# A change to a kernel

A Trainium2 kernel in raw Bass. Each change is traced through the code before it is run; then its result is given, and at the end why.

## The inputs

From the reference program:

~~~python
D_MODEL = 1024
BATCH = 1
SEQ = 256
DEPTH = 2
N_EVEN = (DEPTH + 1) // 2
N_ODD = DEPTH // 2
DN_ALPHA = (2.0 * DEPTH) ** 0.25
DN_BETA = (8.0 * DEPTH) ** -0.25
LN_EPS = 1e-5
NEG = -1e30
Q_BLOCK = 128
GM_WIDTH = D_MODEL // 2
GM_GROUPS = 4
GM_GROUP_DIM = GM_WIDTH // GM_GROUPS
GM_CHUNK = 128
MLA_HEADS = 8
MLA_NOPE = 64
MLA_ROPE = 32
MLA_V = 64
MLA_Q_RANK = D_MODEL // 4
MLA_KV_RANK = D_MODEL // 8
ROPE_BASE = 10000.0
AB_IN = 2 * GM_WIDTH + MLA_Q_RANK + MLA_KV_RANK + MLA_ROPE
AB_MIX = GM_WIDTH + MLA_HEADS * MLA_V
AB_SPLITS = (GM_WIDTH, 2 * GM_WIDTH, 2 * GM_WIDTH + MLA_Q_RANK,
             2 * GM_WIDTH + MLA_Q_RANK + MLA_KV_RANK)
NSA_HEADS = 16
NSA_GROUPS = 2
NSA_HPG = NSA_HEADS // NSA_GROUPS
NSA_DH = 64
NSA_CMP_LEN = 32
NSA_CMP_STRIDE = 16
NSA_CMP_HIDDEN = 256
NSA_SEL_LEN = 64
NSA_TOPK = 8
NSA_SEL_QBLOCK = 64
NSA_WINDOW = 512
NSA_BRANCHES = 3
NSA_KV = NSA_GROUPS * NSA_DH
C_MIX = NSA_HEADS * NSA_DH
NSA_FORCE = 1e4
MOE_GROUPS = 4
def setup_inputs(seed=0):
    out = dict(first_inputs(seed))
    for name, value in second_inputs(seed + 1).items():
        if name != "x":
            out[name + "_2"] = value
    return out
def setup_inputs(seed=0):
    import zlib
    import numpy as np
    out = dict(_drawn_inputs(seed))
    spreads = {}
    factors = {'ab_gm_ln_b': 7.038,
     'ab_mla_q_norm': 5.566,
     'ab_mla_kv_norm': 3.625,
     'c_cmp_pos': 3.972,
     'c_gate_b': 5.108,
     'moe_b_rg': 5.027,
     'moe_b_re': 5.488,
     'norm_mix_2': 7.652,
     'norm_ffn_2': 3.483,
     'attn_q_norm_2': 8.0,
     'attn_k_norm_2': 8.0,
     'moe_b_rg_2': 7.678,
     'moe_b_re_2': 6.547,
     'final_norm_2': 2.834}
    for name, (base, spread) in spreads.items():
        noise = np.random.default_rng([zlib.crc32(name.encode()), seed]).standard_normal(out[name].shape)
        drawn = base * np.exp(spread * noise) if base else spread * noise
        out[name] = __import__('jax').numpy.asarray(drawn.astype(out[name].dtype))
    for name, factor in factors.items():
        out[name] = (out[name] * factor).astype(out[name].dtype)
    return out
~~~

## The kernel

This version passes the check below. Parts that the changes do not touch are left out, as marked.

~~~python
from contextlib import ExitStack
import numpy as np
import concourse.bass as bass
from concourse import mybir
F32 = mybir.dt.float32
I32 = mybir.dt.int32
ALU = mybir.AluOpType
ACT = mybir.ActivationFunctionType
AX = mybir.AxisListType
P = 128
D = 1024
TOK = 256
TT = TOK // P
KC = D // P
# ... lines 15 to 17 left out
SLOT = 4096
# ... lines 19 to 22 left out
SIDE = P // CAP
# ... lines 24 to 32 left out
LN_EPS, RMS_EPS = 1e-5, 1e-6
CONSTS = 9
class Phase:
    def __init__(self, kind, layer, fn=0):
        self.kind, self.layer, self.fn = kind, layer, fn
        self.slot0 = 0
        self.moe = 0
        self.xt = 0
# ... lines 41 to 47 left out
def run_parts(fn, i):
    if fn == FN1:
        return [(i // 2, 2 * (i % 2), 0), (i // 2, 2 * (i % 2) + 1, 0)]
    half, w, pair = (i // 4, i // 2 % 2, i % 2) if i < 8 else ((i - 8) // 2, 2, i % 2)
# ... lines 52 to 54 left out
        self.slot, self.use, self.after = slot, use, after
def ring_places(plan):
    places = []
    last = {}
    uses = [0] * DEEP
    for ph in plan:
# ... lines 61 to 76 left out
def build_model(nc, a, out, plan):
    at = ring_places(plan)
    with ExitStack() as ctx:
        def sb(name, shape, dt=F32):
            return ctx.enter_context(nc.sbuf_tensor(name, shape, dt))
        def sem(name):
            return ctx.enter_context(nc.semaphore(name))
        ring = sb("ring", [P, RING, SLOT])
        X = sb("X", [P, TT, D])
        XT = sb("XT", [P, KC, TOK])
        HM = sb("HM", [P, TT, D])
        gain = sb("gain", [P, D])
        shift = sb("shift", [P, D])
# ... lines 90 to 96 stand in the diff
        work = sb("work", [P, 11248])
        wr = sb("wr", [P, KC, 4 + NE])
        br = sb("br", [4 + NE, 1])
        ident = sb("ident", [P, P])
        ones = sb("ones", [P, P])
        zeros = sb("zeros", [P, P])
        before = sb("before", [P, P])
# ... lines 104 to 107 left out
        stat = sb("stat", [P, 64])
# ... lines 109 to 111 left out
        acc = ctx.enter_context(nc.psum_tensor("acc", [P, TT, D], F32))
        pa = ctx.enter_context(nc.psum_tensor("pa", [P, 2, 512], F32))
        pb = ctx.enter_context(nc.psum_tensor("pb", [P, 2, 512], F32))
# ... lines 115 to 117 left out
        full = [sem(f"slot{i}_full") for i in range(DEEP)]
        freed = sem("slot_freed")
        h_ready = sem("h_ready")
        xt_ps = sem("xt_ps")
        xt_ready = sem("xt_ready")
# ... lines 123 to 129 left out
        var_ready = sem("var_ready")
# ... lines 131 to 136 left out
        S = {}
# ... lines 138 to 148 left out
        def slot(q):
            i = at[q].slot
            return ring[:, i, :] if i < RING else lent[i - RING]
        def slot_wait(eng, q):
            eng.wait_ge(full[at[q].slot], FILL * at[q].use)
# ... lines 154 to 160 left out
        def bc(v, shape):
            return v.to_broadcast(shape)
# ... lines 163 to 182 left out
        def input_wait(eng, ph, t=TT - 1):
# ... lines 184 to 188 left out
        def transpose_tensor(pe, src, ph=None):
# ... lines 190 to 199 left out
        def transpose_vector(dve, n, dst):
            dve.wait_ge(xt_ps, 2 * n + 2)
            nc.vector.tensor_copy(dst[:, :, P:TOK], by_chunk(pb)).then_inc(xt_ready, 1)
# ... lines 203 to 217 left out
        def pow_pool(pool, cols, eps=None):
            n = served.next()
            pool.wait_ge(var_ready, n)
            x = stat[:, cols]
            if eps is not None:
                nc.gpsimd.tensor_scalar(x, x, eps, None, ALU.add).then_inc(eps_added, 1)
                pool.wait_ge(eps_added, n)
            else:
                pool.sem_inc(eps_added, 1)
            nc.gpsimd.tensor_tensor(x, x, half[:, 0:cols.stop - cols.start], ALU.pow).then_inc(rstd_ready, 1)
        def tile_pows(pool, eps, between=None):
# ... lines 229 to 232 left out
        def rstd_wait(dve):
            dve.wait_ge(rstd_ready, awaited.next())
        def ln_vector(dve, ph, link, mixed=False):
# ... lines 236 to 254 left out
        def mod_of(i):
            return mod[:, i * D:(i + 1) * D]
        def square_scalar(act, x, col, to=junk, ready=var_ready):
# ... lines 258 to 260 left out
        def squares_scalar(act, first, to=junk):
# ... lines 262 to 372 left out
        def router_vector(dve, ph, link):
# ... lines 374 to 397 left out
            v.tensor_tensor(dif, l2, l1, ALU.subtract).then_inc(rexp_in, 1)
# ... lines 399 to 417 left out
            dve.sem_inc(extra_ready, 1)
        def whole_sync(sp, ph, g):
            names = moe_names(ph)
            for i in range(moe_slots(ph.fn)):
                q = ph.slot0 + g * moe_slots(ph.fn) + i
                if at[q].after is None and at[q].slot >= RING:
                    lent_wait(sp, ph, at[q].slot)
                w, j, half = run_parts(ph.fn, i)[0]
                src = names[w][g * SIDE + j:g * SIDE + j + 2].rearrange("j (h p r) f -> h p j (r f)", h=ph.fn // FN1, p=P)[half]
                slot_free(sp, q)
                sp.dma_start(slot(q).rearrange("p (j f) -> p j f", j=2), src).then_inc(full[at[q].slot], FILL)
        def lent_wait(sp, ph, i):
            mixer = plan[ph.i - 1]
            if i == DEEP - 1 and ph.fn == FN2:
# ... lines 432 to 440 stand in the diff
            n = moe_slots(ph.fn)
            n_down = ph.fn // P
            rows = SLOT // (2 * SIDE * ph.fn)
            for i in range(n):
                dst = slot_of(i)
                wait_free(i)
                if i < n - n_down:
                    for m, w in enumerate((gate, up)):
                        h = ph.fn // FN1
                        per = moe_slots(ph.fn) - n_down
                        src = w[ex].rearrange("j (h p c r) f -> h c p j (r f)", h=h, p=P, r=rows)[i * h // per, i % (per // h)]
                        sp.dma_start(dst[:, m * SLOT // 2:(m + 1) * SLOT // 2].rearrange("p (j f) -> p j f", j=SIDE), src).then_inc(fills(i), inc)
                else:
                    for m in range(2):
                        c = i - (n - n_down)
                        src = down[bass.ds(g * SIDE + m * 2, 2)].rearrange("j (h p c) f -> h c p j f", p=P, c=2)[c // 2, c % 2]
                        sp.dma_start(dst[:, m * SLOT // 2:(m + 1) * SLOT // 2].rearrange("p (j f) -> p j f", j=2), src).then_inc(fills(i), inc)
# ... lines 458 to 496 left out
        def round_tensor(pe, ph, r, t, wait_full, free, slot_of, whole=False):
# ... lines 498 to 624 left out
        def moe_other(eng, ph, body, last=False):
# ... lines 626 to 670 left out
        MODC = 6 * D // 512
# ... lines 672 to 676 left out
        c_mod = work[:, 9200:9200 + 2 * D]
        d_bank = acc[:, 0, 512:D]
        cond_ready, cond_silu = sem("cond_ready"), sem("cond_silu")
        part_copied, row_ps, row_copied, sel_ready = sem("part_copied"), sem("row_ps"), sem("row_copied"), sem("selectors_ready")
        work_free = sem("work_free")
        bias_loaded = sem("bias_loaded")
        rows_moved = [sem(f"rows_moved{i}") for i in range(2)]
        def rows_count(layer, n):
            done = 0
            for l in range(layer + 1):
                for m in range(n % 2, MODC if l < layer else n + 1, 2):
# ... lines 688 to 693 stand in the diff
            for n in range(MODC):
                q = ph.slot_mod + n
                dst = slot(q).rearrange("p (k c) -> p k c", k=KC)
                src = w[:, n * 512:(n + 1) * 512].rearrange("(k p) c -> p k c", p=P)
                slot_fill(sp, q, [(dst[:, 0:4, :], src[:, 0:4, :]), (dst[:, 4:8, :], src[:, 4:8, :])])
        def cond_vector(dve, layer):
            nc.vector.memset(d_cond, 0.0).then_inc(cond_ready, 1)
        def cond_scalar(act, ph, layer):
            act.wait_ge(cond_ready, layer + 1)
            nc.scalar.activation(d_cond[:, :, 0:2], raw[:, :].rearrange("p (c k) -> p k c", c=2), ACT.Silu).then_inc(cond_silu, 1)
        def between(block, ph, layer, early):
            def step(eng, i):
                n = early + i // 2
                if i % 2 and n < MODC:
                    block(eng, ph, layer, n, early)
            return step
        def block_tensor(pe, ph, layer, n, early):
            if n == 0:
                pe.wait_ge(cond_silu, layer + 1)
            else:
                pe.wait_ge(part_copied, MODC * layer + n)
            q = ph.slot_mod + n
            slot_wait(pe, q)
            w = slot(q).rearrange("p (k c) -> p k c", k=KC)
            for r in range(2):
                for j in range(SIDE):
                    k = SIDE * r + j
                    last = nc.tensor.matmul(d_bank[j * CAP:(j + 1) * CAP, :], d_cond[:, k, :], w[:, k, :], start=(r == 0), stop=(r == 1))
            last.then_inc(freed, 1)
        def block_scalar(act, ph, layer, n, early):
            act.wait_ge(freed, ph.slot_mod + n + 1)
            if n >= 2:
                act.wait_ge(rows_moved[n % 2], rows_count(layer, n - 2))
            nc.scalar.copy(d_part(n, early), d_bank).then_inc(part_copied, 1)
        def rows_pool(pool, layer, early):
            if layer:
                pool.wait_ge(row_ps, MODC + CTXC)
            pool.dma_start(mod_rows[64:64 + MODC, :], a["b_mod_2"][layer].rearrange("(n c) -> n c", c=512)).then_inc(bias_loaded, 16)
            for n in range(MODC):
                pool.wait_ge(part_copied, MODC * layer + n + 1)
                part = d_part(n, early)
                pool.dma_start(mod_rows[4 * n:4 * n + 4, :], part[0:P:CAP, :]).then_inc(rows_moved[n % 2], 16)
                if layer == 0 and n < CTXC:
                    pool.dma_start(mod_rows[48 + 4 * n:52 + 4 * n, :], part[1:P:CAP, :]).then_inc(rows_moved[n % 2], 16)
# ... lines 738 to 756 left out
        def mod_scalar(act, ph):
            act.wait_ge(work_free, ph.layer + 1)
            for lo, hi in ((0, N_SHIFT_SCALE), (N_SHIFT_SCALE, MODC + CTXC)):
                nc.scalar.copy(d_sel[:, lo:hi, :], bc(select[:, lo:hi].unsqueeze(2), [P, hi - lo, P])).then_inc(sel_ready, 1)
            if ph.layer == 0:
# ... lines 762 to 765 left out
                for t in range(TT):
                    nc.scalar.mul(g_cx[:, t, :], ctx_in[:, t, :], stat[:, 34 + t:35 + t]).then_inc(cx_normed, 1)
            for i, n in enumerate(mod_blocks(ph)):
# ... lines 769 to 771 left out
                dst = mod[:, n * 512:(n + 1) * 512] if n < MODC else c_mod[:, (n - MODC) * 512:(n - MODC + 1) * 512]
                nc.scalar.copy(dst, mod_bank(i)).then_inc(row_copied, 1)
# ... lines 774 to 777 left out
        def stream_sync(sp, w, q0, n, kk, width):
            for i in range(n):
                dst = slot(q0 + i)[:, 0:kk * width].rearrange("p (k c) -> p k c", k=kk)
                src = weights_of(w, slice(0, width), kk, i)
# ... lines 782 to 785 left out
        t_e = area.take(2, 2 * 512)
        t_m = area.take(2, 4)
        t_s = area.take(2, 4)
        s_done, s_masked, s_max, s_exp = sem("scores_done"), sem("scores_masked"), sem("scores_max"), sem("scores_exp")
        s_sumr, s_norm, s_pt, s_ptc, s_pv = sem("sum_inverse"), sem("weights_ready"), sem("weights_ps"), sem("weights_copied"), sem("values_done")
# ... lines 791 to 798 stand in the diff
            n0, n = ph.att0, ph.natt
            for i in range(n + 3):
                if i < n:
                    if i >= 2:
                        pe.wait_ge(s_exp, n0 + i - 1)
                    for dst, lhs, rhs in sp["scores"](i, s_banks(i)):
                        last = nc.tensor.matmul(dst, lhs, rhs, start=True, stop=True)
                    last.then_inc(s_done, 1)
                j = i - 2
                if 0 <= j < n:
                    pe.wait_ge(s_norm, n0 + j + 1)
                    if j >= 1:
                        pe.wait_ge(s_ptc, n0 + j)
                    for dst, src in sp["blocks"]:
                        last = nc.tensor.transpose(acc[:, 1, dst:dst + P], sp["e"][:, j % 2, src:src + P], ident[:, :])
                    last.then_inc(s_pt, 1)
                j = i - 3
# ... lines 816 to 823 stand in the diff
                if sp["extra"]:
                    sp["extra"](pe, i)
        def att_scalar(act, ph, sp):
            n0, n = ph.att0, ph.natt
            w = len(sp["blocks"]) * P
            for i in range(n + 3):
                if i < n:
                    act.wait_ge(s_max, n0 + i + 1)
                    if i >= 2:
                        act.wait_ge(s_pt, n0 + i - 1)
                    flat = s_banks(i)[:, :, :].rearrange("p a c -> p (a c)")
                    for lo, k, width in sp["rows"]:
                        for u in range(2):
                            c = slice(u * 512 + lo, u * 512 + lo + width)
                            last = nc.scalar.activation(sp["e"][:, i % 2, c], flat[:, c], ACT.Exp, bias=t_m[:, i % 2, k + u:k + u + 1],
                                                        accum_out=t_s[:, i % 2, k + u:k + u + 1])
                    last.then_inc(s_exp, 1)
                j = i - 2
                if 0 <= j < n:
                    act.wait_ge(s_pt, n0 + j + 1)
                    if j >= 2:
                        act.wait_ge(s_pv, n0 + j - 1)
                    nc.scalar.copy(sp["pt"][:, j % 2, 0:w], acc[:, 1, 0:w]).then_inc(s_ptc, 1)
# ... lines 847 to 853 stand in the diff
            n0, n = ph.att0, ph.natt
            v = nc.vector
            for i in range(n + 1):
# ... lines 857 to 871 left out
                if j >= 0:
                    dve.wait_ge(s_exp, n0 + j + 1)
                    sums = t_s[:, j % 2, 0:2 * len(sp["rows"])]
                    v.reciprocal(sums, sums).then_inc(s_sumr, 1)
                    dve.wait_ge(s_sumr, n0 + j + 1)
                    if sp["gate"]:
                        sums = sums.rearrange("p (t u) -> p t u", u=2)
                        v.tensor_tensor(sums, sums, sp["gate"](j), ALU.mult).then_inc(s_gated, 1)
                        dve.wait_ge(s_gated, j + 1)
                    for lo, k, width in sp["rows"]:
# ... lines 882 to 887 stand in the diff
                for c in range(KC):
                    if t == 0 and c % 4 == 0:
                        slot_wait(pe, q0 + c // 4)
                    w = slot(q0 + c // 4).rearrange("p (k c) -> p k c", k=4)[:, c % 4, :]
                    for h in range(2):
                        last = nc.tensor.matmul(acc[:, t, h * 512:(h + 1) * 512], XT[:, c, t * P:(t + 1) * P], w[:, h * 512:(h + 1) * 512],
                                                start=(c == 0), stop=(c == KC - 1))
                    if c == 3 and t == 1:
                        last.then_inc(freed, 1)
                if t == 0:
                    last.then_inc(mix_done, 1)
            last.then_inc(freed, 1)
            pe.wait_ge(freed, q0 + 2)
            pe.sem_inc(mix_done, 1)
        NH, HD, NKV = 16, 64, 4
# ... lines 903 to 905 left out
        g_k = work[:, 0:2048].rearrange("p (t j u e) -> p t j u e", t=4, j=NKV, u=2)
        g_hct = area.take(KC, TOK)
        g_q = g_hct
        g_v = area.take(4, NKV * HD)
        g_tmp = area.take(D)
        area.at = 8480
        g_root = area.take(48)
        g_turn = area.take(TT, 2, 2, 2, HD // 2)
        g_rope = rope[:, :].rearrange("p (t s a e) -> p t s a e", t=TT, s=2, a=2)
# ... lines 915 to 1020 stand in the diff
                    for u in range(2):
# ... lines 1022 to 1080 stand in the diff
        f_copied = [sem(f"dft_copied{i}") for i in range(2)]
        def fourier_sync(sp, ph):
            stream_sync(sp, a["fourier_w_o_2"][0], ph.slot0, 2, 4, D)
        def ahead_pool(pool, ph):
            if plan[ph.i + 1].layer == 0:
                pool.wait_ge(phase_done, ph.i)
# ... lines 1087 to 1093 stand in the diff
            cx = stat[:, 34:34 + TT]
            nc.gpsimd.tensor_scalar(cx, cx, RMS_EPS, None, ALU.add).then_inc(cx_rstd, 1)
            pool.wait_ge(cx_rstd, 1)
            nc.gpsimd.tensor_tensor(cx, cx, half[:, 0:TT], ALU.pow).then_inc(cx_rstd, 1)
# ... lines 1098 to 1100 left out
        def fourier_tensor(pe, ph):
            input_wait(pe, ph)
            pe.wait_ge(f_loaded, 16)
# ... lines 1104 to 1120 left out
        def fourier_scalar(act, ph):
            for c in range(1, KC, 2):
# ... lines 1123 to 1125 left out
                nc.scalar.mul(f_a[:, c, TOK:], ps[:, TOK:], -1.0).then_inc(f_copied[1], 1)
            act.wait_ge(f_done, 1)
            nc.scalar.copy(XT[:, 0:4, :], acc[:, 0, :].rearrange("p (k c) -> p k c", c=TOK)).then_inc(s_out, 1)
# ... lines 1129 to 1142 left out
        NM, NOPE, ROPE, MV = 8, 64, 32, 64
        HQ = NOPE + ROPE
        GW = D // 2
        NGM = GW // P
# ... lines 1147 to 1193 left out
        def ab_spec():
            def scores(i, banks):
                for t in range(TT):
                    for u in range(2):
                        w = (t + 1) * P
                        yield banks[:, u, t * P:t * P + w], b_qt[:, 2 * i + u, t * P:(t + 1) * P], b_kt[:, 2 * i + u, 0:w]
            def values(i, weights):
                for t in range(TT):
                    for u in range(2):
# ... lines 1203 to 1209 stand in the diff
            stream_sync(sp, a["ab_w_o"][0], ph.slot0 + 4, 2, 4, D)
        def ab_pool(pool, ph):
            pool.wait_ge(consts, CONSTS)
            nc.gpsimd.memset(b_qt[HQ:P, :, :], 0.0).then_inc(pad_cleared, 1)
# ... lines 1214 to 1222 left out
        def ab_tensor(pe, ph):
            transpose_tensor(pe, X, ph)
            pe.wait_ge(xt_ready, 2 * (ph.xt + 1))
            for k in range(KC):
                q = ph.slot0 + k // 2
                if k % 2 == 0:
                    slot_wait(pe, q)
                w = slot(q)[:, 0:2 * AB_IN].rearrange("p (k c) -> p k c", k=2)[:, k % 2, :]
                fl = dict(start=(k == 0), stop=(k == KC - 1), skip_group_check=True)
# ... lines 1232 to 1234 left out
                for t in range(TT):
                    lat = XT[:, k, t * P:(t + 1) * P]
                    nc.tensor.matmul(acc[:, t, 0:GW], lat, w[:, GW:2 * GW], **fl)
                    last = nc.tensor.matmul(acc[:, t, 512:512 + LAT], lat, w[:, 2 * GW:AB_IN], **fl)
                if k % 2:
                    last.then_inc(freed, 1)
# ... lines 1241 to 1367 left out
            def rotate(dst1, dst2, x1, x2, cos, sin, u1, u2):
                link(v.tensor_tensor(u1, x1, sin, ALU.mult))
                link(v.tensor_tensor(u2, x2, sin, ALU.mult))
                link(v.tensor_tensor(dst1, x1, cos, ALU.mult))
                link(v.tensor_tensor(dst2, x2, cos, ALU.mult))
                link(v.tensor_tensor(dst1, dst1, u2, ALU.subtract))
                link(v.tensor_tensor(dst2, dst2, u1, ALU.add))
# ... lines 1375 to 1401 left out
        SH, SG, SD = 16, 2, 64
        CL, CS = 32, 16
        NB = TOK // CS - CL // CS + 1
# ... lines 1405 to 1407 left out
        CC = CL * SD // P
# ... lines 1409 to 1438 left out
        def nsa_spec(extra=None):
            def scores(i, banks):
                pair, br = i // 2, i % 2
# ... lines 1442 to 1446 left out
            def values(i, weights):
                pair, br = i // 2, i % 2
                g = 2 * pair // (SH // SG)
                dst = [acc[u * SD:(u + 1) * SD, 0, 0:TOK] for u in range(2)]
                if br == 0:
                    for u in range(2):
                        yield dst[u], n_vc[:, g, :], n_pct[:, 2 * pair + u, :], True, False
                for t in range(TT):
                    for u in range(2):
# ... lines 1456 to 1462 stand in the diff
            stream_sync(sp, a["c_w_in"][0], ph.slot0, 4, 2, C_IN)
            for i, w in enumerate((a["c_w_ck1"][0], a["c_w_cv1"][0])):
                stream_sync(sp, w, ph.slot0 + 4 + i, 1, CC, HID)
            w_mod_sync(sp, ph, 0)
            stream_sync(sp, a["c_w_o"][0], ph.slot_mod + MODC, 2, 4, D)
        def nsa_pool(pool, ph):
            pool.wait_ge(phase_done, ph.i)
            for dst, src in ((n_w2[:, 0, :, :], a["c_w_ck2"][0].rearrange("(c p) n -> p c n", p=P)),
# ... lines 1471 to 1477 stand in the diff
                pool.dma_start(dst, src).then_inc(small, 16)
            nc.gpsimd.memset(n_open, 1.0).then_inc(n_opened, 1)
            nc.gpsimd.memset(n_shut, 0.0).then_inc(n_opened, 1)
            pool.wait_ge(n_opened, 2)
# ... lines 1482 to 1491 left out
        def nsa_tensor(pe, ph):
            transpose_tensor(pe, X, ph)
            pe.wait_ge(xt_ready, 2 * (ph.xt + 1))
            def w_of(k):
                return slot(ph.slot0 + k // 2)[:, 0:2 * C_IN].rearrange("p (k c) -> p k c", k=2)[:, k % 2, :]
            for k in range(KC):
                if k % 2 == 0:
                    slot_wait(pe, ph.slot0 + k // 2)
# ... lines 1500 to 1708 left out
        def _(dve):
# ... lines 1710 to 1713 left out
            for ph in plan:
                if ph.kind == "moe":
# ... lines 1716 to 1718 left out
                    if ph.i + 1 < len(plan) and plan[ph.i + 1].kind == "mod":
                        dve.sem_inc(work_free, 1)
# ... lines 1721 to 1727 left out
                dve.sem_inc(phase_done, 1)
                if ph.i + 1 < len(plan) and ph.fn == FN1 and plan[ph.i + 1].kind == "mod":
                    dve.sem_inc(x_ready, TT)
            if final:
                dve.wait_ge(ln_loaded, 32 * (last_ph.ln + 2))
                for t in range(TT):
                    rstd_wait(dve)
                    nc.vector.scalar_tensor_tensor(X[:, t, :], X[:, t, :], stat[:, 32 + t:33 + t], gain[:, :], ALU.mult, ALU.mult).then_inc(result_ready, 1)
def make_plan(kinds):
    plan = []
    slot = 0
    moe = xt = h = ln = small = att = out_ = masked = rows = mix = x = 0
    for i, (kind, layer, fn) in enumerate(kinds):
        ph = Phase(kind, layer, fn)
        ph.i = i
        block1 = kind in ("ab", "nsa") or fn == FN1
        if not block1 and kind != "mod":
            h += 1
        ph.narrow = sum(q.fn == FN1 for q in plan)
        ph.slot0, ph.moe, ph.xt, ph.h, ph.ln, ph.att0, ph.out0, ph.masked0 = slot, moe, xt, h, ln, att, out_, masked
        ph.natt = {"ab": 4, "nsa": 16, "gqa": 16}.get(kind, 0)
# ... lines 1749 to 1755 stand in the diff
        moe += kind == "moe"
        xt += {"mod": 0, "fourier": 0, "gqa": 2}.get(kind, 1)
        att += ph.natt
        out_ += ph.nout
        masked += ph.natt if kind in ("ab", "nsa") else 0
        ln += kind not in ("mod", "gqa")
        ph.lnh = h
        h += block1
        ph.mix = mix
# ... lines 1765 to 1767 left out
        ph.x0 = x
# ... lines 1769 to 1816 left out
~~~

## The check

Each version is built for the chip and then run in the instruction-level simulator with its race detector on. The run must end, and the outputs must be finite and agree with the reference within bounds. A version can fail by a data race, a semaphore race, a deadlock, NaN or inf, wrong values, a read of memory that it has not written, or a refusal by the build. The simulator fills memory that was never written with NaN and refuses most reads of bytes that still belong to an earlier tile. The race detector takes semaphore waits and drains, with what follows from them, as order. Queue order serves between TensorE's matmuls and transposes, except in the row-tile case below; on another engine it does not order a compute instruction's write after an earlier compute instruction's read, whatever the distance. It also counts as data races, when nothing orders them, two engines on one PSUM bank and 32-partition quadrant, reads included; two matmuls from different row tiles of one tiling mode into one bank and quadrant; and two Pool instructions in which different Q7 cores both read or both write the same 16 partitions, the cores being counted from each operand's start partition. A wait on an engine's compute instruction covers its earlier compute instructions. Most reads of SBUF or PSUM bytes last written under another tensor's name are refused, padding included.

## Change 1, to the kernel above

~~~diff
--- before.py
+++ after.py
@@ -90,7 +90,7 @@
         mod = sb("mod", [P, 6 * D])
         mod_rows = sb("mod_rows", [P, 512])
         select = sb("select", [P, 16])
-        early = sb("early", [P, D])
+        early_rows = sb("early", [P, D])
         raw = sb("raw", [P, 2 * KC])
         rope = sb("rope", [P, TT * 64])
         hgain = sb("hgain", [P, 2, 64])
@@ -432,9 +432,9 @@
                 sp.wait_ge(h_ready, TT * ph.h)
             else:
                 sp.wait_ge(s_out, mixer.out0 + mixer.nout)
-                if mixer.kind in ("nsa", "gqa"):
+                if mixer.kind == "nsa":
                     for n in (MODC - 2, MODC - 1):
-                        sp.wait_ge(rows_moved[n % 2], rows_count(mixer.kind == "gqa", n))
+                        sp.wait_ge(rows_moved[n % 2], rows_count(0, n))
         def round_sync(sp, ph, g, wait_free, fills, slot_of, inc):
             gate, up, down = moe_names(ph)
             ex = bass.ds(g * SIDE, SIDE)
@@ -688,6 +688,8 @@
                     done += 32 if l == 0 and m < CTXC else 16
             return done
         def d_part(n, early):
+            if early is None:
+                return early_rows[:, n % 2 * 512:(n % 2 + 1) * 512]
             return work[:, 5120 + n % 2 * 512:5632 + n % 2 * 512] if n >= early else XT[:, 2 * (n % 2):2 * (n % 2) + 2, :].rearrange("p k c -> p (k c)")
         def w_mod_sync(sp, ph, layer):
             w = a["w_mod_2"][layer]
@@ -791,8 +793,8 @@
         s_gated, s_out = sem("gated_inverse"), sem("heads_copied")
         def s_banks(i):
             return (pa, pb)[i % 2]
-        CAUSAL = dict(e=t_e, rows=[(0, 0, P), (P, 2, TOK)], blocks=[(0, 0), (P, P), (2 * P, 512), (3 * P, 512 + P), (512, TOK), (512 + P, 512 + TOK)])
-        WHOLE = dict(e=HM, rows=[(0, 0, 512)], blocks=[(b * P, b * P) for b in range(8)])
+        CAUSAL = dict(e=t_e, places=1, extra_vector=None, rows=[(0, 0, P), (P, 2, TOK)], blocks=[(0, 0), (P, P), (2 * P, 512), (3 * P, 512 + P), (512, TOK), (512 + P, 512 + TOK)])
+        WHOLE = dict(e=t_e, places=2, rows=[(0, 0, 512)], blocks=[(b * P, b * P) for b in range(8)])
         def pair_rows(v, lo, w):
             return v.rearrange("p (u c) -> p u c", u=2)[:, :, lo:lo + w]
         def att_tensor(pe, ph, sp):
@@ -816,8 +818,8 @@
                 if j >= 0:
                     pe.wait_ge(s_ptc, n0 + j + 1)
                     done = j // sp["per_pair"]
-                    if j % sp["per_pair"] == 0 and done:
-                        pe.wait_ge(s_out, ph.out0 + ph.nout - n // sp["per_pair"] + done)
+                    if j % sp["per_pair"] == 0 and done >= sp["places"]:
+                        pe.wait_ge(s_out, ph.out0 + ph.nout - n // sp["per_pair"] + done - sp["places"] + 1)
                     for dst, lhs, rhs, first, end in sp["values"](j, sp["pt"][:, j % 2, :]):
                         last = nc.tensor.matmul(dst, lhs, rhs, start=first, stop=end, skip_group_check=True)
                     last.then_inc(s_pv, 1)
@@ -847,7 +849,8 @@
                 j = i - 3
                 if j >= 0 and j % sp["per_pair"] == sp["per_pair"] - 1:
                     act.wait_ge(s_pv, n0 + j + 1)
-                    nc.scalar.copy(sp["out"][:, j // sp["per_pair"], :], acc[:, 0, 0:TOK]).then_inc(s_out, 1)
+                    to, heads = sp["out"](j // sp["per_pair"])
+                    nc.scalar.copy(to, heads).then_inc(s_out, 1)
                 if sp["extra"]:
                     sp["extra"](act, i)
         def att_vector(dve, ph, sp):
@@ -882,6 +885,8 @@
                         x = pair_rows(sp["e"][:, j % 2, :], lo, width)
                         last = v.tensor_tensor(x, x, bc(t_s[:, j % 2, k:k + 2].unsqueeze(2), [P, 2, width]), ALU.mult)
                     last.then_inc(s_norm, 1)
+                if sp["extra_vector"]:
+                    sp["extra_vector"](dve, i)
         def out_tensor(pe, ph, q0):
             pe.wait_ge(s_out, ph.out0 + ph.nout)
             for t in range(TT):
@@ -915,106 +920,142 @@
         g_kt = work[:, 9200:11248].rearrange("p (j t) -> p j t", j=NKV)
         cx_loaded, cx_var, cx_rstd, cx_normed = sem("context_loaded"), sem("context_squares"), sem("context_rstd"), sem("context_normed")
         cx_ready, q_copied = sem("context_ready"), sem("q_copied")
-        g_sq = [g_tmp, XT[:, 4:8, :].rearrange("p k c -> p (k c)")]
-        q_squared = sem("queries_squared")
-        qk_var, qk_root = sem("qk_squares"), sem("qk_roots")
-        qk_ready, qkt_ps, qkt_copied = sem("qk_ready"), sem("qkt_ps"), sem("qkt_copied")
-        G_EARLY = 3
-        def gqa_spec(extra=None):
+        g_sq = [shift[:, :], t_e[:, 0, :]]
+        kv_done, q_done, q_squared = sem("keys_values_done"), sem("queries_done"), sem("queries_squared")
+        k_ready, kt_ps, kt_copied = sem("keys_ready"), sem("keys_t_ps"), sem("keys_t_copied")
+        q_ready, qt_ps, qt_copied = sem("queries_ready"), sem("queries_t_ps"), sem("queries_t_copied")
+        PAIRS = NH // 2
+        def gqa_spec(extra=None, extra_vector=None):
             def scores(i, banks):
-                pair, t = i // TT, i % TT
+                t, pair = i // PAIRS, i % PAIRS
                 for u in range(2):
                     r = slice(u * HD, (u + 1) * HD)
                     yield banks[:, u, :], g_q[r, pair, t * P:(t + 1) * P], g_kt[r, 2 * pair // (NH // NKV), :]
             def values(i, weights):
-                pair, t = i // TT, i % TT
-                j = 2 * pair // (NH // NKV)
+                j = 2 * (i % PAIRS) // (NH // NKV)
                 for b in range(4):
                     for u in range(2):
-                        yield (acc[u * HD:(u + 1) * HD, 0, t * P:(t + 1) * P], g_v[:, b, j * HD:(j + 1) * HD],
+                        yield (acc[u * HD:(u + 1) * HD, 0, i % 2 * P:(i % 2 + 1) * P], g_v[:, b, j * HD:(j + 1) * HD],
                                weights[:, (4 * u + b) * P:(4 * u + b + 1) * P], b == 0, b == 3)
-            return dict(WHOLE, scores=scores, values=values, masked=False, gate=None, per_pair=TT, extra=extra, out=XT,
-                        pt=work[:, 0:2048].rearrange("p (a c) -> p a c", a=2))
+            def out(n):
+                t, pair = n // PAIRS, n % PAIRS
+                return XT[:, pair, t * P:(t + 1) * P], acc[:, 0, n % 2 * P:(n % 2 + 1) * P]
+            return dict(WHOLE, scores=scores, values=values, masked=False, gate=None, per_pair=1, extra=extra, extra_vector=extra_vector,
+                        out=out, pt=work[:, 0:2048].rearrange("p (a c) -> p a c", a=2))
+        BLOCK_AT = {i: n for n, i in enumerate([1, 2, 3, 4, *range(7, MODC + 3)])}
+        TURN_AT = {5: 0, 6: 1}
+        def second_heads(h):
+            return acc[:, 0, 512:D].rearrange("p (k c) -> p k c", c=P), g_q[:, 4 * h:4 * h + 4, P:TOK]
         def gqa_sync(sp, ph):
             stream_sync(sp, a["attn_w_qkv_2"][0], ph.slot0, 4, 2, D + 2 * NKV * HD)
             w_mod_sync(sp, ph, 1)
             stream_sync(sp, a["attn_w_o_2"][0], ph.slot_mod + MODC, 2, 4, D)
         def gqa_pool(pool, ph):
             tile_pows(pool, RMS_EPS)
-            rows_pool(pool, 1, G_EARLY)
+            pow_pool(pool, slice(32, 48))
+            for t in range(TT):
+                pow_pool(pool, slice(16 * t, 16 * t + 16))
+            rows_pool(pool, 1, None)
             next_router_pool(pool, ph)
         def gqa_tensor(pe, ph):
+            def w_of(k):
+                return slot(ph.slot0 + k // 2)[:, 0:3072].rearrange("p (k c) -> p k c", k=2)[:, k % 2, :]
             transpose_tensor(pe, HM, ph)
+            pe.wait_ge(xt_ready, 2 * (ph.xt + 1))
+            for k in range(KC):
+                if k % 2 == 0:
+                    slot_wait(pe, ph.slot0 + k // 2)
+                for t in range(TT):
+                    last = nc.tensor.matmul(acc[:, 0, t * 512:(t + 1) * 512], XT[:, k, t * P:(t + 1) * P], w_of(k)[:, D:D + 512],
+                                            start=(k == 0), stop=(k == KC - 1))
+            last.then_inc(kv_done, 1)
             pe.wait_ge(cx_ready, 1)
-            pe.wait_ge(xt_ready, 2 * (ph.xt + 1))
             transpose_tensor(pe, g_cx)
             pe.wait_ge(xt_ready, 2 * (ph.xt + 2))
             for k in range(KC):
-                q = ph.slot0 + k // 2
-                if k % 2 == 0:
-                    slot_wait(pe, q)
-                w = slot(q)[:, 0:3072].rearrange("p (k c) -> p k c", k=2)[:, k % 2, :]
                 for t in range(TT):
-                    fl = dict(start=(k == 0), stop=(k == KC - 1))
-                    lat = XT[:, k, t * P:(t + 1) * P]
-                    for h in range(2):
-                        nc.tensor.matmul(acc[:, t, h * 512:(h + 1) * 512], lat, w[:, h * 512:(h + 1) * 512], **fl)
-                    nc.tensor.matmul(pa[:, t, :], lat, w[:, D:D + 512], **fl)
-                    last = nc.tensor.matmul(pb[:, t, :], g_hct[:, k, t * P:(t + 1) * P], w[:, D:D + 512], **fl)
-                if k % 2:
-                    last.then_inc(freed, 1)
-            pe.wait_ge(q_copied, TT)
-            for n in range(G_EARLY):
-                block_tensor(pe, ph, 1, n, G_EARLY)
-            pe.wait_ge(part_copied, MODC + G_EARLY)
-            for t in range(TT):
-                pe.wait_ge(qk_ready, t + 1)
-                for c in range(KC):
-                    last = nc.tensor.transpose(acc[:, c // 4, (c % 4) * TOK + t * P:(c % 4) * TOK + (t + 1) * P],
-                                               HM[:, t, c * P:(c + 1) * P], ident[:, :])
-            pe.wait_ge(qk_ready, TT + 1)
+                    last = nc.tensor.matmul(pa[:, t, :], g_hct[:, k, t * P:(t + 1) * P], w_of(k)[:, D:D + 512],
+                                            start=(k == 0), stop=(k == KC - 1))
+            last.then_inc(kv_done, 1)
+            for k in range(KC):
+                for h in range(2):
+                    last = nc.tensor.matmul(acc[:, 1, h * 512:(h + 1) * 512], XT[:, k, 0:P], w_of(k)[:, h * 512:(h + 1) * 512],
+                                            start=(k == 0), stop=(k == KC - 1))
+            last.then_inc(q_done, 1)
+            pe.wait_ge(k_ready, 1)
             for j in range(NKV):
                 for t in range(4):
                     last = nc.tensor.transpose((pa, pb)[j // 2][:, j % 2, t * P:(t + 1) * P],
                                                work[:, (t * NKV + j) * P:(t * NKV + j + 1) * P], ident[:, :])
-            last.then_inc(qkt_ps, 1)
-            pe.wait_ge(qkt_copied, 2)
-            att_tensor(pe, ph, gqa_spec(between(block_tensor, ph, 1, G_EARLY)))
+            last.then_inc(kt_ps, 1)
+            for k in range(KC):
+                for h in range(2):
+                    last = nc.tensor.matmul(acc[:, 0, h * 512:(h + 1) * 512], XT[:, k, P:TOK], w_of(k)[:, h * 512:(h + 1) * 512],
+                                            start=(k == 0), stop=(k == KC - 1))
+                if k % 2:
+                    last.then_inc(freed, 1)
+            pe.wait_ge(q_ready, 1)
+            for c in range(KC):
+                last = nc.tensor.transpose(acc[:, 1, c * P:(c + 1) * P], HM[:, 0, c * P:(c + 1) * P], ident[:, :])
+            last.then_inc(qt_ps, 1)
+            pe.wait_ge(kt_copied, 2)
+            pe.wait_ge(qt_copied, 2)
+            pe.wait_ge(q_copied, TT)
+            def extra(pe, i):
+                if i in BLOCK_AT:
+                    if i == 7:
+                        pe.wait_ge(qt_copied, 4)
+                    block_tensor(pe, ph, 1, BLOCK_AT[i], None)
+                if i in TURN_AT:
+                    h = TURN_AT[i]
+                    if h == 0:
+                        pe.wait_ge(part_copied, MODC + 4)
+                        pe.wait_ge(q_ready, 2)
+                    else:
+                        pe.wait_ge(qt_copied, 3)
+                    for c in range(4):
+                        last = nc.tensor.transpose(second_heads(h)[0][:, c, :], HM[:, 1, (4 * h + c) * P:(4 * h + c + 1) * P], ident[:, :])
+                    last.then_inc(qt_ps, 1)
+            att_tensor(pe, ph, gqa_spec(extra))
             out_tensor(pe, ph, ph.slot_mod + MODC)
         def gqa_scalar(act, ph):
             transpose_scalar(act, ph.xt, XT)
             transpose_scalar(act, ph.xt + 1, g_hct)
             cond_scalar(act, ph, 1)
+            act.wait_ge(q_done, 1)
+            nc.scalar.activation(g_sq[0], acc[:, 1, :], ACT.Square).then_inc(q_squared, 1)
+            nc.scalar.copy(HM[:, 0, :], acc[:, 1, :]).then_inc(q_copied, 1)
+            act.wait_ge(kt_ps, 1)
+            nc.scalar.copy(g_kt[:, 0:2, :], pa[:, :, :]).then_inc(kt_copied, 1)
+            nc.scalar.copy(g_kt[:, 2:4, :], pb[:, :, :]).then_inc(kt_copied, 1)
             act.wait_ge(freed, ph.slot0 + 4)
-            for t in range(TT):
-                nc.scalar.activation(g_sq[t], acc[:, t, :], ACT.Square).then_inc(q_squared, 1)
-                nc.scalar.copy(HM[:, t, :], acc[:, t, :]).then_inc(q_copied, 1)
-            for n in range(G_EARLY):
-                block_scalar(act, ph, 1, n, G_EARLY)
-                if n == 0:
-                    act.wait_ge(qk_var, 1)
-                    nc.scalar.activation(g_root, stat[:, 0:48], ACT.Sqrt).then_inc(qk_root, 1)
-            for n in (G_EARLY - 2, G_EARLY - 1):
-                act.wait_ge(rows_moved[n % 2], rows_count(1, n))
-            act.wait_ge(qkt_ps, 1)
-            nc.scalar.mul(g_q[:, 0:4, :], acc[:, 0, :].rearrange("p (k c) -> p k c", c=TOK), HD ** -0.5)
-            nc.scalar.copy(g_kt[:, 0:2, :], pa[:, :, :]).then_inc(qkt_copied, 1)
-            att_scalar(act, ph, gqa_spec(between(block_scalar, ph, 1, G_EARLY)))
+            nc.scalar.activation(g_sq[1], acc[:, 0, :], ACT.Square).then_inc(q_squared, 1)
+            nc.scalar.copy(HM[:, 1, :], acc[:, 0, :]).then_inc(q_copied, 1)
+            act.wait_ge(qt_ps, 1)
+            nc.scalar.mul(g_q[:, 0:4, 0:P], acc[:, 1, 0:512].rearrange("p (k c) -> p k c", c=P), HD ** -0.5).then_inc(qt_copied, 1)
+            def extra(act, i):
+                if i in BLOCK_AT:
+                    block_scalar(act, ph, 1, BLOCK_AT[i], None)
+                if i in TURN_AT:
+                    turned, to = second_heads(TURN_AT[i])
+                    act.wait_ge(qt_ps, 2 + TURN_AT[i])
+                    nc.scalar.mul(to, turned, HD ** -0.5).then_inc(qt_copied, 1)
+            att_scalar(act, ph, gqa_spec(extra))
         def gqa_vector(dve, ph, link):
             v = nc.vector
             cond_vector(dve, 1)
             dve.wait_ge(small, ph.small)
             dve.wait_ge(row_copied, ph.rows0 - MODC + N_SHIFT_SCALE)
-            link(v.scalar_tensor_tensor(shift[:, :], mod_of(1), 1.0, early[:, :], ALU.add, ALU.mult))
-            link(v.scalar_tensor_tensor(c_mod[:, D:], c_mod[:, D:], 1.0, early[:, :], ALU.add, ALU.mult))
+            link(v.scalar_tensor_tensor(shift[:, :], mod_of(1), 1.0, early_rows[:, :], ALU.add, ALU.mult))
+            link(v.scalar_tensor_tensor(c_mod[:, D:], c_mod[:, D:], 1.0, early_rows[:, :], ALU.add, ALU.mult))
             for t in range(TT):
                 modulate_vector(dve, link, 0, t, TT * (ph.h - 1) + t + 1)
+            transpose_vector(dve, ph.xt, XT)
             dve.wait_ge(cx_normed, TT)
             for t in range(TT):
                 link(v.tensor_tensor(g_cx[:, t, :], g_cx[:, t, :], c_mod[:, D:], ALU.mult))
                 link(v.tensor_tensor(g_cx[:, t, :], g_cx[:, t, :], c_mod[:, 0:D], ALU.add))
             dve.sem_inc(cx_ready, 1)
-            transpose_vector(dve, ph.xt, XT)
             transpose_vector(dve, ph.xt + 1, g_hct)
             for w in range(2):
                 for c in range(2):
@@ -1022,59 +1063,69 @@
                         g = hgain[:, w, :].rearrange("p (a u e) -> p a u e", a=2, u=2)[:, :, u, :]
                         link(v.tensor_tensor(g_turn[:, :, w, c, u, :].rearrange("p t (a e) -> p t a e", a=2), g_rope[:, :, c, :, :],
                                              bc(g.unsqueeze(1), [P, TT, 2, 16]), ALU.mult))
-            dve.wait_ge(freed, ph.slot0 + 4)
-            for i, bank in enumerate((pa, pb)):
+            for i, bank in enumerate((acc[:, 0, :].rearrange("p (t c) -> p t c", t=TT), pa)):
+                dve.wait_ge(kv_done, i + 1)
+                link(v.tensor_copy(g_k[:, 2 * i:2 * i + 2, :, 0, :], bank[:, :, 0:256].rearrange("p t (j e) -> p t j e", j=NKV)))
                 link(v.tensor_copy(g_v[:, 2 * i:2 * i + 2, :], bank[:, :, 256:512]))
-                link(v.tensor_copy(g_k[:, 2 * i:2 * i + 2, :, 0, :], bank[:, :, 0:256].rearrange("p t (j e) -> p t j e", j=NKV)))
             keys = work[:, 0:2048].rearrange("p (n u e) -> p n u e", u=2, e=HD)[:, :, 0, :]
-            for t in range(TT):
-                dve.wait_ge(q_squared, t + 1)
-                link(v.tensor_reduce(stat[:, 16 * t:16 * t + 16], g_sq[t].rearrange("p (h e) -> p h e", e=HD), AX.X, ALU.add))
-            sq = g_sq[0].rearrange("p (h e) -> p h e", e=HD)
+            sq = g_tmp.rearrange("p (h e) -> p h e", e=HD)
             link(v.tensor_tensor(sq, keys, keys, ALU.mult))
             link(v.tensor_reduce(stat[:, 32:48], sq, AX.X, ALU.add))
-            link(v.tensor_scalar(stat[:, 0:48], stat[:, 0:48], 1.0 / HD, RMS_EPS, ALU.mult, ALU.add))
-            dve.sem_inc(qk_var, 1)
-            dve.wait_ge(qk_root, 1)
-            rs, x = g_root, stat[:, 0:48]
-            link(v.reciprocal(rs, rs))
-            link(v.tensor_tensor(x, x, rs, ALU.mult))
-            link(v.tensor_tensor(x, x, rs, ALU.mult))
-            link(v.tensor_scalar(x, x, -0.5, 1.5, ALU.mult, ALU.add))
-            link(v.tensor_tensor(x, x, rs, ALU.mult))
-            def rotate(x, t, w):
+            v.tensor_scalar(stat[:, 32:48], stat[:, 32:48], 1.0 / HD, RMS_EPS, ALU.mult, ALU.add).then_inc(var_ready, 1)
+            def rotate(x, t, w, parts=(0, 1, 2)):
                 n = x.shape[1]
                 x5 = x.rearrange("p h (a u e) -> p h a u e", a=2, u=2)
                 x1, x2 = x5[:, :, :, 0, :], x5[:, :, :, 1, :]
                 turn = [[bc(g_turn[:, t, w, c, u, :].rearrange("p (a e) -> p a e", a=2).unsqueeze(1), [P, n, 2, 16]) for u in range(2)] for c in range(2)]
                 u1, u2 = (g_tmp[:, o:o + 32 * n].rearrange("p (h a e) -> p h a e", h=n, a=2) for o in (0, 512))
-                link(v.tensor_tensor(u1, x1, turn[1][0], ALU.mult))
-                link(v.tensor_tensor(u2, x2, turn[1][1], ALU.mult))
-                link(v.tensor_tensor(x1, x1, turn[0][0], ALU.mult))
-                link(v.tensor_tensor(x2, x2, turn[0][1], ALU.mult))
-                link(v.tensor_tensor(x1, x1, u2, ALU.subtract))
-                link(v.tensor_tensor(x2, x2, u1, ALU.add))
-            for t in range(TT):
-                dve.wait_ge(q_copied, t + 1)
-                x = HM[:, t, :].rearrange("p (h e) -> p h e", e=HD)
-                link(v.tensor_tensor(x, x, bc(stat[:, 16 * t:16 * t + 16].unsqueeze(2), [P, 16, HD]), ALU.mult))
-                rotate(x, t, 0)
-                dve.sem_inc(qk_ready, 1)
+                if 0 in parts:
+                    link(v.tensor_tensor(u1, x1, turn[1][0], ALU.mult))
+                    link(v.tensor_tensor(u2, x2, turn[1][1], ALU.mult))
+                if 1 in parts:
+                    link(v.tensor_tensor(x1, x1, turn[0][0], ALU.mult))
+                    link(v.tensor_tensor(x2, x2, turn[0][1], ALU.mult))
+                if 2 in parts:
+                    link(v.tensor_tensor(x1, x1, u2, ALU.subtract))
+                    link(v.tensor_tensor(x2, x2, u1, ALU.add))
+            rstd_wait(dve)
             link(v.tensor_tensor(keys, keys, bc(stat[:, 32:48].unsqueeze(2), [P, 16, HD]), ALU.mult))
             for t in range(TT):
                 rotate(keys[:, t * NKV:(t + 1) * NKV, :], t, 1)
             own = keys[:, TT * NKV:, :]
             link(v.tensor_tensor(own, own, bc(hgain[:, 1, :].unsqueeze(1), [P, TT * NKV, HD]), ALU.mult))
-            link(v.tensor_copy(work[:, 0:2048].rearrange("p (n u e) -> p n u e", u=2, e=HD)[:, :, 1, :], keys))
-            dve.sem_inc(qk_ready, 1)
-            dve.wait_ge(qkt_ps, 1)
-            v.tensor_scalar(g_q[:, 4:8, :], acc[:, 1, :].rearrange("p (k c) -> p k c", c=TOK), HD ** -0.5, None, ALU.mult)
-            v.tensor_copy(g_kt[:, 2:4, :], pb[:, :, :]).then_inc(qkt_copied, 1)
-            att_vector(dve, ph, gqa_spec())
+            v.tensor_copy(work[:, 0:2048].rearrange("p (n u e) -> p n u e", u=2, e=HD)[:, :, 1, :], keys).then_inc(k_ready, 1)
+            def spread(t):
+                dve.wait_ge(q_squared, t + 1)
+                cols = stat[:, 16 * t:16 * t + 16]
+                link(v.tensor_reduce(cols, g_sq[t].rearrange("p (h e) -> p h e", e=HD), AX.X, ALU.add))
+                v.tensor_scalar(cols, cols, 1.0 / HD, RMS_EPS, ALU.mult, ALU.add).then_inc(var_ready, 1)
+            def heads(t):
+                return HM[:, t, :].rearrange("p (h e) -> p h e", e=HD)
+            def scale(t):
+                return v.tensor_tensor(heads(t), heads(t), bc(stat[:, 16 * t:16 * t + 16].unsqueeze(2), [P, 16, HD]), ALU.mult)
+            spread(0)
+            rstd_wait(dve)
+            dve.wait_ge(q_copied, 1)
+            link(scale(0))
+            rotate(heads(0), 0, 0)
+            dve.sem_inc(q_ready, 1)
+            spread(1)
+            dve.wait_ge(qt_ps, 1)
+            v.tensor_scalar(g_q[:, 4:8, 0:P], acc[:, 1, 512:D].rearrange("p (k c) -> p k c", c=P), HD ** -0.5, None, ALU.mult).then_inc(qt_copied, 1)
+            def extra(dve, i):
+                if i == 0:
+                    rstd_wait(dve)
+                    dve.wait_ge(q_copied, TT)
+                    link(scale(1))
+                elif i <= 3:
+                    rotate(heads(1), 1, 0, (i - 1,))
+                    if i == 3:
+                        dve.sem_inc(q_ready, 1)
+            att_vector(dve, ph, gqa_spec(extra_vector=extra))
             mixed_vector(dve, ph, link)
         GD = D // 4
         area = Area(work)
-        f_tab = early[:, :].rearrange("p (t s n) -> p t s n", t=TT, s=2)
+        f_tab = early_rows[:, :].rearrange("p (t s n) -> p t s n", t=TT, s=2)
         f_a = area.take(KC, 2 * TOK)
         f_loaded = sem("dft_tables_loaded")
         f_ps, f_done = sem("dft_ps"), sem("dft_done")
@@ -1087,7 +1138,9 @@
                 pool.dma_start(ctx_in, a["ctx_2"][0].rearrange("(t p) d -> p t d", p=P)).then_inc(cx_loaded, 16)
             else:
                 pool.wait_ge(cx_ready, 1)
-                pool.dma_start(early[:, :].rearrange("p (t n) -> p t n", t=TT), a["dft"].rearrange("(t p) n -> p t n", p=P)).then_inc(f_loaded, 16)
+                for n in (MODC - 2, MODC - 1):
+                    pool.wait_ge(rows_moved[n % 2], rows_count(1, n))
+                pool.dma_start(early_rows[:, :].rearrange("p (t n) -> p t n", t=TT), a["dft"].rearrange("(t p) n -> p t n", p=P)).then_inc(f_loaded, 16)
                 gain_pool(pool, plan[ph.i + 2].ln, a["norm_mix_2"][1])
         def context_pow(pool):
             pool.wait_ge(cx_var, TT)
@@ -1203,7 +1256,7 @@
                         w = TOK - t * P
                         yield (acc[u * MV:(u + 1) * MV, 0, t * P:TOK], b_vals[:, t, (2 * i + u) * MV:(2 * i + u + 1) * MV],
                                weights[:, t * 512 + u * w:t * 512 + (u + 1) * w], t == 0, t == 1)
-            return dict(CAUSAL, scores=scores, values=values, masked=True, gate=None, per_pair=1, extra=None, out=XT[:, NGM:KC, :],
+            return dict(CAUSAL, scores=scores, values=values, masked=True, gate=None, per_pair=1, extra=None, out=lambda n: (XT[:, NGM + n, :], acc[:, 0, 0:TOK]),
                         pt=work[:, 4096:6144].rearrange("p (a c) -> p a c", a=2))
         def ab_sync(sp, ph):
             stream_sync(sp, a["ab_w_in"][0], ph.slot0, 4, 2, AB_IN)
@@ -1456,7 +1509,7 @@
                         w = TOK - t * P
                         yield (dst[u][:, t * P:TOK], n_v[:, t, br * 2 * P + g * SD:br * 2 * P + (g + 1) * SD],
                                weights[:, t * 512 + u * w:t * 512 + (u + 1) * w], False, br == 1 and t == 1)
-            return dict(CAUSAL, scores=scores, values=values, masked=True, per_pair=2, extra=extra, out=XT,
+            return dict(CAUSAL, scores=scores, values=values, masked=True, per_pair=2, extra=extra, out=lambda n: (XT[:, n, :], acc[:, 0, 0:TOK]),
                         pt=work[:, 9200:11248].rearrange("p (a c) -> p a c", a=2),
                         gate=lambda i: n_gate[:, :, (i % 2 + 1) * SH + i // 2 * 2:(i % 2 + 1) * SH + i // 2 * 2 + 2])
         def nsa_sync(sp, ph):
@@ -1471,7 +1524,7 @@
                              (n_w2[:, 1, :, :], a["c_w_cv2"][0].rearrange("(c p) n -> p c n", p=P)),
                              (n_pos, a["cmp_pos_cols"]), (n_gb, a["c_gate_b"][0].partition_broadcast(P))):
                 pool.dma_start(dst, src).then_inc(small, 16)
-            for dst, src in ((raw[:, :], a["cond"]), (early[:, :], a["norm_mix_2"][0].partition_broadcast(P)),
+            for dst, src in ((raw[:, :], a["cond"]), (early_rows[:, :], a["norm_mix_2"][0].partition_broadcast(P)),
                              (rope[:, :].rearrange("p (t e) -> p t e", t=TT), a["rope_axes"].rearrange("(t p) e -> p t e", p=P)),
                              (hgain[:, 0, :], a["attn_q_norm_2"][0].partition_broadcast(P)),
                              (hgain[:, 1, :], a["attn_k_norm_2"][0].partition_broadcast(P))):
@@ -1749,7 +1802,7 @@
         ph.slot_mod = slot + {"nsa": 6, "gqa": 4}.get(kind, 0)
         ph.rows0 = rows
         rows += {0: 16, 1: 12}[layer] if kind == "mod" else 0
-        ph.nout = {"ab": 5, "nsa": 8, "gqa": 8, "fourier": 2}.get(kind, 0)
+        ph.nout = {"ab": 5, "nsa": 8, "gqa": 16, "fourier": 2}.get(kind, 0)
         small += 16 * {"ab": 0, "nsa": 9, "moe": 0, "gqa": 0, "fourier": 0, "mod": 0}[kind]
         ph.small = small
         slot += ph.slots()
~~~

### Trace

1. Hunks in order.
- `early` becomes `early_rows`; tensor name "early" kept.
- `lent_wait`: `rows_moved` waits only for nsa.
- `d_part(n, None)` returns halves of `early_rows`.
- Specs gain `places`, `extra_vector`; `WHOLE` takes `e=t_e`, not HM.
- `att_tensor`: `s_out` wait shifted by `places`.
- `att_scalar`: `out` becomes a function.
- `att_vector`: calls `extra_vector`.
- gqa rewritten: keys/values into `acc[:, 0]` and `pa`, queries into `acc[:, 1]` then `acc[:, 0]`; semaphores `kv_done`, `q_done`, `k_ready`, `kt_ps`, `kt_copied`, `q_ready`, `qt_ps`, `qt_copied`; `g_sq = [shift, t_e[:, 0]]`; three more `pow_pool` calls; `BLOCK_AT`, `TURN_AT` use `acc[:, 0, 512:D]`.
- `ahead_pool` waits on `rows_moved`.
- ab/nsa `out` lambdas; gqa `nout` 16.

2. Banks. `acc` is [P, 2, 1024] fp32, four banks: A0 `acc[:,0,0:512]`, A1 `acc[:,0,512:D]` (`d_bank`), A2 and A3 `acc[:,1]`. `pa` and `pb` hold two each. The Trainium skill, "PSUM — Partial Sum Buffer", says two engines on one bank and quadrant collide even at disjoint columns, so order is needed per bank, not per address.

3. Key/value matmuls into A0, A1. They follow `xt_ready >= 2*(xt+1)`. DVE reads after `kv_done >= 1`. Context matmuls into `pa` follow `xt_ready >= 2*(xt+2)`, which covers both copies of the context transpose. The second `transpose_tensor` overwrites `pa`/`pb` after the first `xt_ready` wait. Closed.

4. Does PE overwrite those banks before DVE copies them? The key transposes into `pa`/`pb` and the tile-1 query matmuls into A0/A1 come after `pe.wait_ge(k_ready, 1)`. `k_ready` rides on the DVE copy that follows the `g_k`/`g_v` copies, and a wait on it covers the earlier ones. That line settles both.

5. Tile-0 queries in A2/A3. ACT squares and copies after `q_done`. The transposes into A2/A3 wait on `q_ready >= 1`; DVE gives it after `q_copied >= 1` and the linked rotate, so ACT's reads are done. Then ACT reads A2 (`acc[:,1,0:512]`) and DVE reads A3: different banks. PE enters attention after `qt_copied >= 2`. Only those two increments exist at that point, since the third needs `qt_ps >= 2`. No ambiguity.

6. `shift` as `g_sq[0]`: is DVE still reading it? The modulation produces HM, which precedes the transpose, `xt_ready` and `q_done`. ACT's write follows `q_done`. HM tile 0 is overwritten after the same wait, past PE's transposes of HM. Ordered.

7. `t_e[:, 0]` as `g_sq[1]`. ACT writes it after `freed >= slot0+4`, DVE reads it in `spread(1)` after `q_squared >= 2`. ACT's first exp writes `e[:, 0]` after `s_max >= n0+1`, given by DVE later in its stream (lines 857 to 871 left out). Whether `t_e` overlaps `g_hct`, `g_v` or `g_tmp` depends on `Area` offsets that are left out.

8. `var_ready` counts. New increments: keys, `spread(0)`, `spread(1)`; Pool serves (32:48), (0:16), (16:32) in that order, and DVE has three `rstd_wait` calls in that order. Each increment after the first follows a `rstd_wait` for the previous one: keys, wait, `spread(0)`, wait, `spread(1)`, wait at extra i=0. The removed Sqrt path takes `qk_var` and `qk_root` with it, none left waiting. `pow` on Pool with `eps=None` bumps `eps_added` once, keeping the count. The width of `half` (16 needed) is declared in lines left out.

9. Turns in A1. PE at i=5 waits `part_copied >= MODC+4` (blocks 0 to 3 at i=1..4 copied) and `q_ready >= 2` (DVE at i=3). DVE at i=3 needs `s_exp` for j=2, ACT there needs block copies for i≤1, PE at i=2: no cycle. i=6 waits `qt_copied >= 3`, i=7 waits `qt_copied >= 4` before block 4. `BLOCK_AT` is 1..4 and 7..14, twelve blocks. Scores for tile 1 begin at i=8, after `qt_copied >= 4`. The destination `g_q[:, 4h:4h+4, P:TOK]` is disjoint from the tile-0 columns still read. These hold.

10. `early_rows` as parts. ACT's copy of block 0 follows PE's block matmul, which follows `k_ready`, hence DVE's reads of the gain. Reuse waits `rows_moved[n % 2]`. `ahead_pool` waits for n=10, 11 before the dft load, and those DMAs were issued earlier in Pool's stream by `rows_pool`. The wait dropped from `lent_wait` guarded `work[:, 5120:]`, which gqa no longer uses for parts. Nothing open here.

11. Values and output copies. With `per_pair=1`, `nout=16`, n=16, `places=2`, PE waits at j≥2 for `s_out >= out0 + 16 - 16 + j - 2 + 1 = out0 + j - 1`, that is copies 0..j-2. Values j write `acc[u*HD:(u+1)*HD, 0, i % 2 * P:(i % 2 + 1) * P]`: columns 0:128 or 128:256, all 128 partitions over u=0,1. Both places lie in A0. ACT's copy n reads `acc[:, 0, n % 2 * P:(n % 2 + 1) * P]` after `s_pv >= n0+n+1`, also A0, all four quadrants.

12. Is copy 0 ordered against values 1? By hand:
- PE i=3: values 0, `s_pv` = n0+1.
- ACT i=3: exp 3, weight copy j=1 (`s_ptc` = n0+2), then waits `s_pv >= n0+1` and issues copy 0 from A0 columns 0:128.
- PE i=4: waits `s_exp >= n0+3` (exp 2, ACT i=2), `s_norm >= n0+3` (from exp 2), `s_ptc >= n0+2` twice (ACT i=3, issued before copy 0). `done = 1 < places`, so no `s_out` wait. Values 1 write A0 columns 128:256.
- PE's extra at i=3 waited `part_copied >= MODC+2`, block 1, copied at ACT i=2: also before copy 0.
In the other direction, copy 0 waits only on `s_pv >= n0+1`, which does not cover values 1. Nothing orders the pair: a TensorE write and a ScalarE read on bank A0, same quadrants.

13. Later trips. j=8 waits `s_out >= out0+7` (copies 0..6) while copy 7 reads A0; `s_ptc >= n0+9` comes from ACT i=10, again ahead of copy 7. j=15 waits for copies 0..13, leaving copy 14 free. The conflict repeats on every trip from j=1. The earlier code waited for all previous copies (`+ done`), which `places=1` still gives ab and nsa: `done - 1 + 1`.

14. Remaining places. `out_tensor` waits `s_out >= out0+16`, matching 16 copies into `XT[:, pair, t*P:(t+1)*P]`, which cover XT. XT writes follow the last query matmul through `s_pv`. Four `freed` increments for the weight slots remain. New operands are fp32, Pool's compute touches only SBUF, DVE takes one PSUM input each. No SBUF tensor is added.

15. Weighing. The phases before attention close on printed waits, apart from the `Area` offsets and the width of `half`. The fault in steps 11 to 13 is independent of schedule: the two alternating places share bank A0 and values j is never ordered with copy j-1. The check is expected to report a PSUM bank conflict, first at values 1 against copy 0 in the gqa phase.

Verdict before the run: it fails with a data race (chance of passing: 7 in 100).

### Result

The version failed with a data race.

~~~text
PsumBankConflict: PSUM bank conflict (core 0): PE WRITE(acc) and the earlier Activation READ(acc) both use PSUM bank 0, partitions 0-31, and nothing orders them: the earlier instruction is Activation instruction #263 and engine PE is only synchronized with Activation instructions through #262.
Prior Instruction I-9326 : ACT TensorCopy wait:S[values_done]>=21 out=[dt.float32@XT_set:[[2048, 128], [1, 128]]] in=[dt.float32@acc_set:[[2048, 128], [1, 128]]]  update:S[heads_copied]++1
Current Instruction I-5331 :  PE Matmult wait:S[weights_copied]>=22 out=[dt.float32@acc_set+128:[[2048, 64], [1, 128]]] in=[dt.float32@work_set+1024:[[11248, 128], [1, 128]], dt.float32@work_set+4096:[[11248, 128], [1, 64]]] start_tensor_calc=True stop_tensor_calc=False tile_size=(128, 64) tile_position=(0, 0) 
~~~

## Trying a fix

Steps 11 to 13 found it: `values_done>=21` marks output copy 0, Activation #263; PE's `weights_copied>=22` marks values 1 at `acc_set+128`, synchronized only through #262. `places=2` in `WHOLE` drops the needed `heads_copied` wait. Every other bank is in use, so the wait must return.

~~~diff
--- before.py
+++ after.py
@@ -795,5 +795,5 @@
             return (pa, pb)[i % 2]
         CAUSAL = dict(e=t_e, places=1, extra_vector=None, rows=[(0, 0, P), (P, 2, TOK)], blocks=[(0, 0), (P, P), (2 * P, 512), (3 * P, 512 + P), (512, TOK), (512 + P, 512 + TOK)])
-        WHOLE = dict(e=t_e, places=2, rows=[(0, 0, 512)], blocks=[(b * P, b * P) for b in range(8)])
+        WHOLE = dict(e=t_e, places=1, rows=[(0, 0, 512)], blocks=[(b * P, b * P) for b in range(8)])
         def pair_rows(v, lo, w):
             return v.rearrange("p (u c) -> p u c", u=2)[:, :, lo:lo + w]
~~~

Values j now wait for `out0 + j`, so copy j-1 has finished reading bank 0. ACT issues that copy in its trip j+2, and it needs only values j-1, which PE issued one trip earlier, so no cycle forms. Sixteen copies still match `nout`. The main risk is a second fault the conflict hid: overlap of `t_e` in the left-out `Area` offsets, or the order of the `pow_pool` calls against `tile_pows`. Chance of passing: 77 in 100.

The patched version passed the check.

The pass bears out the cause: with `places=1`, values j wait for copy j-1, so accesses to bank 0 alternate on every trip, a cure in the simulator (the patched version was not run on a chip). It gives up only the values matmuls running ahead of a copy; the two column places and the rest of the change stay. `places` is now 1 in both specs. The risks the forecast named, partly about left-out lines, did not show. The code shows no other place to mend.

## Why change 1 failed

The rule that decides comes from the message, and the Trainium skill, "PSUM — Partial Sum Buffer", agrees: a bank holds 512 fp32 columns, and disjoint columns of one bank and quadrant still collide. Before the change, `and done` with `+ done` made PE wait for every earlier copy. A chip would be harmed too whenever the two overlap: that page reports error 1004 and wrong data read. Not run on a chip.

The trace in hindsight. Steps 11 to 13 decided the case and hold; step 12 named the very pair that the message reports. Conflicts past j=1 were counted but never reported by a run. Steps 7 and 8 left the `Area` offsets and the width of `half` open; the patched version keeps those lines and passes, which settles both for the simulator. Step 3 (banks of `transpose_tensor`), step 9 ("`s_exp` for j=2") and step 10 (what the wait dropped from `lent_wait` guarded) rested on left-out lines without saying so. The trace named no second fault, and the run of the patched version showed none.

To carry over. When a change lets matmuls run ahead of a PSUM copy by alternating output places, compute each place's bank (512 fp32 columns) and quadrants. If they share a bank and quadrant, check that waits, or what follows from them, order every matmul into it against every copy out of it, also where the two touch different columns.
